# A change to a kernel

A Trainium2 kernel in raw Bass. Each change is traced through the code before it is run; then its result is given, and at the end why.

## The inputs

From the reference program:

~~~python
D_MODEL = 1024
BATCH = 1
SEQ = 256
DEPTH = 2
CHUNK = 64
N_META = 16
Q_BLOCK = 128
N_A = max(1, DEPTH // 2)
N_B = DEPTH - N_A
N_HEADS = 8
A_HEAD_DIM = D_MODEL // N_HEADS
A_KV_HEADS = 2
IDX_HEADS = 8
IDX_DIM = 64
TOPK_MAX = 256
A_Q = N_HEADS * A_HEAD_DIM
A_KV = A_KV_HEADS * A_HEAD_DIM
A_IDXQ = IDX_HEADS * IDX_DIM
A_SPLITS = [A_Q, A_Q + A_KV, A_Q + 2 * A_KV, A_Q + 2 * A_KV + A_IDXQ,
            A_Q + 2 * A_KV + A_IDXQ + IDX_DIM]
A_IN = A_Q + 2 * A_KV + A_IDXQ + IDX_DIM + IDX_HEADS
B_HEAD_DIM = D_MODEL // (2 * N_HEADS)
B_V_DIM = 2 * B_HEAD_DIM
B_Q = 2 * N_HEADS * B_HEAD_DIM
B_KV = 2 * N_HEADS * B_HEAD_DIM + N_HEADS * B_V_DIM
REL_BUCKETS = 32
REL_MAX_DIST = 128
D_FF = 2816
CONV_W = 3
EPS = 1e-6
NEG_INF = -1e30
FAR_CHUNK = 1 << 30
N_A_2 = DEPTH // 2
N_B_2 = DEPTH - N_A_2
GMLP_BLOCK = 128
GATE_DIM = 2 * D_MODEL
A_GROUPS = 8
A_GROUP_DIM = GATE_DIM // A_GROUPS
B_HEADS = 8
QK_NOPE = 128
QK_ROPE = 64
V_HEAD = 128
Q_LORA = 384
KV_LORA = 256
def setup_inputs(seed=0):
    out = dict(first_inputs(seed))
    for name, value in second_inputs(seed + 1).items():
        if name != "x":
            out[name + "_2"] = value
    return out
def setup_inputs(seed=0):
    import zlib
    import numpy as np
    out = dict(_drawn_inputs(seed))
    spreads = {}
    factors = {'qn_a': 3.452,
     'kn_a': 3.548,
     'lam_q1': 8.0,
     'conv_b': 4.437,
     'a_ln_v_g_2': 6.651,
     'a_ln_v_b_2': 8.0,
     'b_q_norm_g_2': 8.0,
     'kv_src_norm_g_2': 5.405,
     'kv_a_norm_g_2': 4.799}
    for name, (base, spread) in spreads.items():
        noise = np.random.default_rng([zlib.crc32(name.encode()), seed]).standard_normal(out[name].shape)
        drawn = base * np.exp(spread * noise) if base else spread * noise
        out[name] = __import__('jax').numpy.asarray(drawn.astype(out[name].dtype))
    for name, factor in factors.items():
        out[name] = (out[name] * factor).astype(out[name].dtype)
    return out
~~~

## The kernel

This version passes the check below. Parts that the changes do not touch are left out, as marked.

~~~python
import numpy as np
import concourse.bass as bass
from concourse import mybir
from contextlib import ExitStack
F32 = mybir.dt.float32
F32R = mybir.dt.float32r
I32 = mybir.dt.int32
ALU = mybir.AluOpType
ACT = mybir.ActivationFunctionType
AX = mybir.AxisListType
P = 128
D = 1024
DT = D // P
META = 16
T = META + 256
# ... lines 16 to 114 left out
def build(nc, x, meta, table, w_in_a, w_o_a, w_kv_b, w_q_b, w_o_b, w_up, w_down, a_w_in, a_w_s,
          a_b_s, a_w_out, b_w_q_a, b_w_q_b, b_w_o, kv_w_a, kv_w_b, mlp_w1, mlp_w2, positions,
          vecs, lams, consts, onehot, out):
    with ExitStack() as ctx:
        def sb(name, shape, dt=F32):
            return ctx.enter_context(nc.sbuf_tensor(name, shape, dt))
        def sem(name):
            return ctx.enter_context(nc.semaphore(name))
# ... lines 123 to 130 left out
        vbuf = sb("vbuf", [P, 5248])
        skew = sb("skew", [P, 3200])
# ... lines 133 to 173 left out
        S = {k: sem(k) for k in (
# ... lines 175 to 179 left out
        raw_loaded = [sem(f"raw_loaded{i}") for i in range(R)]
        steps = {"dve": 0, "pool": 0}
        def done(eng, ins, which):
            steps[which] += 1
            ins.then_inc(S[which + "_step"], 1)
            eng.wait_ge(S[which + "_step"], steps[which])
# ... lines 186 to 198 left out
                    return full(w_in_a, 2112, 8)
                c = 1536 + P * (j - 1) if j < 5 else 1024 + P * (j - 6) if j < 10 else P * (j - 10)
                return full(w_in_a, c)
            if name in ("wo_a", "wo_b", "wo_c"):
                w = {"wo_a": w_o_a, "wo_b": w_o_b, "wo_c": b_w_o}[name]
                return full(w, P * j, i_per=4 * P)
            if name in ("up0", "up1"):
                return full(w_up[int(name[-1])], P * (j // 2) + DFF * (j % 2), i_per=2 * P)
            if name in ("down0", "down1"):
                m, b = divmod(j, 3)
                return full(w_down[int(name[-1])], P * m, kk=min(8, FT - 8 * b), k0=8 * b, i_per=4 * P)
            if name == "kvb":
                kind, c = TILES_B[j]
                if kind == "q":
                    return full(w_q_b, P * c)
                return full(w_kv_b, P * (c if kind == "k" else 8 + c))
            if name == "gv":
                c, b = divmod(j, 4)
                return [((k, k + 1, 0, 512), kt(a_w_in, 2 * b + k, 2 * b + k + 1, GATE + 512 * c, 512))
                        for k in range(2)]
            if name == "gu":
                return full(a_w_in, P * j)
            if name == "gout":
                m, b = divmod(j, 2)
                return full(a_w_out, P * m, k0=8 * b, i_per=4 * P)
            if name in ("mlp0", "mlp1"):
                return full(mlp_w1[int(name[-1])], P * j, i_per=4 * P)
            if name in ("mlpd0", "mlpd1"):
                m, b = divmod(j, 4)
                return full(mlp_w2[int(name[-1])], P * m, k0=8 * b, i_per=4 * P)
            if name == "kva":
                if j < 2:
                    return full(kv_w_a, P * j)
                return [((0, 8, 0, 64), kt(kv_w_a, 0, 8, KVL, ROPE)),
                        ((0, 8, 64, 128), kt(kv_w_a, 0, 8, KVL, ROPE))]
            if name == "qa":
                return full(b_w_q_a, P * j)
            wkv = kv_w_b.rearrange("(k p) (h c) -> p k h c", p=P, h=H)
            kind, j = BLOCKS_C[j]
            if kind in "nv":
                o = 0 if kind == "n" else NOPE
                return [((k, k + 1, 0, 512), wkv[:, k, 4 * j:4 * j + 4, o:o + P]) for k in range(2)]
            wq = b_w_q_b.rearrange("(k p) (h c) -> p k h c", p=P, h=H)
            if kind == "q":
                return [((3 * a, 3 * a + 3, 0, P), wq[:, :, 2 * j + a, 0:P]) for a in range(2)]
            return [((3 * a, 3 * a + 3, 0, P), [wq[:, k, 4 * j + 2 * a:4 * j + 2 * a + 2,
                                                   NOPE:NOPE + ROPE] for k in range(3)])
                    for a in range(2)]
        h_flat = h[:, :, :].rearrange("p n t -> p (n t)")
        xh_flat = xh[:, :, :].rearrange("p n t -> p (n t)")
        xl_flat = xl[:, :, :].rearrange("p n t -> p (n t)")
        def seg(buf, i, per, off, stride, lo, hi):
            if i is None:
                return buf[:, off * stride + lo:off * stride + hi]
            return buf[:, bass.ds(i * (per * stride) + off * stride + lo, hi - lo)]
        def vcol(name, i, per, off):
            return vec[:, col(i, per, VC[name] + off)]
        def ring(off, n, width=T):
            return scr[:, off:off + n * width].rearrange("p (n t) -> p n t", n=n)
        u_ring, c_ring = ring(0, 4), ring(1088, 4)
        qi, ki, wi = ring(0, 4), None, None
        qi = vbuf[:, 0:1088].rearrange("p (n t) -> p n t", n=4)
        ki, wi = vbuf[:, 1088:1360], vbuf[:, 1360:1632]
        vr_a = vbuf[:, 1632:2176].rearrange("p (n t) -> p n t", n=2)
        vn_a = vbuf[:, 2176:2944].rearrange("p (t c) -> p t c", t=3)
        score = qk[:, 10:12, :]
        ident_r = wide_h[:, 4352:4480]
        keep = wide_h[:, 4480:5024].rearrange("p (q t) -> p q t", q=2)
        wn, best = of[:, 0:16], of[:, 16:24]
        sq_b = [skew[:, 2176:2448], skew[:, 2448:2720]]
        vr_b, junk_b = [skew[:, 2720:2992], acc[:, :]], skew[:, 2992:3120]
        meta_sq, meta_fac, meta_out = sq_t[:, 0:P], sq_t[:, P:2 * P], vbuf[:, 2048:2176]
        vn_b = vbuf[:, 2176:5248].rearrange("p (t c) -> p t c", t=3)
        on_b = vbuf[:, 0:2048].rearrange("p (t h c) -> p t h c", t=2, h=8)
        vv = vbuf[:, 0:4096].rearrange("p (t c) -> p t c", t=2)
        qk_flat = qk[:, :, :].rearrange("p n t -> p (n t)")
        ws_nat, ws_t, ws_sum, bs_row = (qk_flat[:, 1024 * k:1024 * (k + 1)]
                                        .rearrange("p (g c) -> p g c", g=8) for k in range(4))
        bns = fk_a
        cosb, sinb, mk = skew[:, 0:256], skew[:, 256:512], skew[:, 512:768]
# ... lines 279 to 284 stand in the diff
        c_sq = scr[:, 1280:2560].rearrange("p (n t) -> p n t", n=5)
        lg = scr[:, 0:1632].rearrange("p (r m t) -> p r m t", r=LR, m=2)
        pt = scr[:, 1632:2400].rearrange("p (r b c) -> p r b c", r=2, b=3)
        lg_m = sq_t[:, 0:256].rearrange("p (m h t) -> p m h t", m=2, h=8)
        pt_m = vbuf[:, 2048:2176].rearrange("p (h t) -> p h t", h=8)
        onehot_sb, table_sb, lam_sb = (qk_flat[:, 0:RELS], qk_flat[:, 400:408],
                                       qk_flat[:, 412:416])
        rel_sb = scr[:, 0:RELS]
        cols_late, eps_k, eps_q = cols(3), cols(6), cols(6)
        lam_prod, lam_neg, lam_e = cols(2), cols(1), cols(2)
        fkv = cols(2)
        inv_fq = fk_a[:, 24:48]
        meta_col = cols(16)
        pos_raw = skew[:, 1024:1280].bitcast(I32)
        names = ("wi_turned idx_relu rel_read idx_sc a_sq a_ssq v_turned fk_ready v_read fk_spread "
                 "kn_ready b_sq b_ssq mb_written mb_read kb_sum kb_fac qb_sum qb_fac qb_half ob_scaled "
                 "ob_hi ob_squared ob_fac vb_zeroed ws_turned ws_ready ws_summed v_normed sv_read sv_done "
                 "gp_gelu gp_prod gp_hi gp_lo c_ssq c_sqd c_hi c_lo kp_copied swapped fkv_ready "
                 "fkv_spread rotated hg_ready fk_sum fq_sum ln_var ln_rstd rot_ang rot_sin q_zeroed "
                 "idx_used ob_sum skew_masked").split()
        (wi_turned, idx_relu, rel_read, idx_sc, a_sq, a_ssq, v_turned, fk_ready, v_read, fk_spread,
         kn_ready, b_sq, b_ssq, mb_written, mb_read, kb_sum, kb_fac, qb_sum, qb_fac, qb_half, ob_scaled,
         ob_hi, ob_squared, ob_fac, vb_zeroed, ws_turned, ws_ready, ws_summed, v_normed, sv_read, sv_done,
         gp_gelu, gp_prod, gp_hi, gp_lo, c_ssq, c_sqd, c_hi, c_lo, kp_copied, swapped, fkv_ready,
         fkv_spread, rotated, hg_ready, fk_sum, fq_sum, ln_var, ln_rstd, rot_ang, rot_sin, q_zeroed,
         idx_used, ob_sum, skew_masked) = [sem(k) for k in names]
# ... lines 311 to 316 stand in the diff
        x_kept, x_squared = sem("x_kept"), sem("x_squared")
        last_squared, out_scaled = sem("last_squared"), sem("out_scaled")
        x_loaded = {tt: sem(f"x_loaded_{tt}") for tt in "ABM"}
        late_params = sem("late_params")
        keep_ready, bias_ready, fq_negated, roots_ready = [sem(k) for k in "keep_ready bias_ready fq_negated roots_ready".split()]
        ffn = {k: sem(f"ffn_{k}") for k in ("cin", "ca", "cd", "silu", "gated", "hi", "lo")}
        mlp = {k: sem(f"mlp_{k}") for k in ("hi", "sq", "lo")}
        def fac(buf, r, tt):
            return buf[:, 3 * r + tt:3 * r + tt + 1]
        def facs(buf, r0, n, tt):
            return buf[:, 3 * r0 + tt:3 * (r0 + n - 1) + tt + 1:3]
        att_sems = [sem("att_" + k) for k in (
            "products logits exps probs turned copied outputs out_hi out_lo "
            "meta_products meta_logits meta_exps meta_probs meta_turned meta_copied meta_outputs "
            "meta_out_hi meta_out_lo meta_even meta_read").split()]
        class Att:
            def __init__(self, name, maps, base, meta, fq):
                self.name, self.maps, self.base, self.meta, self.fq = name, maps, base, meta, fq
                self.ob = {"a": 0, "b": 8, "c": 8}[name]
                self.units = [(hh, qt) for qt in "AB" for hh in range(H)]
                if name == "b":
                    self.units = [(hh, qt) for hh in range(H) for qt in "AB"]
                if name == "c":
                    self.units = [(2 * i + e, qt) for i in range(4) for qt in "AB" for e in range(2)]
                (self.qk, self.l, self.e, self.p, self.t, self.pt, self.pv, self.oh,
                 self.ol, self.mq, self.ml, self.me, self.mp, self.mt, self.mpt, self.mpv,
                 self.mo0, self.mo, self.meven, self.mread) = att_sems
            def keys(self, qt):
                lo = META if self.name == "c" else 0
                return lo, TOK[qt][1]
            def blocks(self, qt):
                own = {"A": ["A"], "B": ["A", "B"]}[qt]
                return own if self.name == "c" else own + ["M"]
        def half_heads(att, buf, r0, tt=None):
            v = buf[:, 0:24 * att.maps].rearrange("p (m x) -> p m x", m=att.maps)
            if tt is None:
                return v[:, :, 3 * r0:3 * (r0 + 4)]
            return v[:, :, 3 * r0 + tt:3 * (r0 + 3) + tt + 1:3]
        def half_columns(att, n):
            return neg_half[:, 0:att.maps * n].rearrange("p (m x) -> p m x", m=att.maps)
        att_a, att_b, att_c = Att("a", 1, 0, 0, 1), Att("b", 2, 16, 1, 4),\
            Att("c", 1, 32, 2, 4)
        ssq_bank = misc[2]
        def att_done(eng, att):
            eng.wait_ge(att.ol, att.ob + 8)
            if att.name == "a":
                eng.wait_ge(att.mo, att.meta + 1)
        SKEW_IN = 16 * P // SHIFTS
        INDEX = {6: [0, 1], 7: [2, 3, 4], 8: [5, 6, 7], 9: [8, 9], 10: [10, 11], 11: [12, 13],
                 12: [14, 15]}
        def INDEX_BANK(n):
            return misc[n % 3] if n < 8 else misc[n % 2]
        FIRST_BLOCKS = {1: [0], 6: [1], 7: [2]}
        def first_raw(n):
            raw = w_raw[:, n % R, :]
            if n > 0:
                return raw, lambda buf: buf[:, n % R, :]
            raw = raw.rearrange("p (k m) -> p k m", k=8)[:, :, 0:64].unsqueeze(2)
            return (raw.to_broadcast([P, 8, 2, 64]),
                    lambda buf: buf[:, 0, :].rearrange("p (k e m) -> p k e m", k=8, e=2))
        LG_B, TP_B, MB_B, SUM_B = stream[0:2], misc[2], misc[0], misc[3]
        def pv_b(u):
            bk = stream[3] if u in (12, 13) else misc[1]
            return bk[:, P * (u % 2):P * (u % 2 + 1)]
        def lg_b(u):
            if u in (12, 14):
                return [stream[2][:, 144 * m:144 * (m + 1)] for m in range(2)]
            return LG_B
        def query_b(hh, m):
            return qk[:, 4 * (hh // 2 % 2) + 2 * m + hh % 2, :]
        def lg_banks(att, u):
            return {"a": LG_BANK[u % 2], "b": lg_b(u), "c": [misc[u % 2]]}[att.name]
        def tp_bank(att, v):
            return misc[2] if att.name == "c" else TP_BANK[v % 2]
        def bank_c(e):
            return stream[2 + e % 2]
        TURNED_C = misc[3]
        def tiles_before(e, keys):
            return sum((kind == "n") == keys for kind, _, _ in TILES_C[:e])
        def mb_before(item):
# ... lines 397 to 400 left out
        def out_columns(q, half):
            return vbuf[:, 1024 * q + 512 * half:1024 * q + 512 * (half + 1)]
# ... lines 403 to 413 left out
        bias_a = {"A": vbuf[:, 0:8 * 144].rearrange("p (h x) -> p h x", h=8),
                  "B": vbuf[:, 2944:2944 + 8 * T].rearrange("p (h x) -> p h x", h=8)}
# ... lines 416 to 464 left out
        def _(pe):
# ... lines 466 to 1004 left out
                product(s, None, g, **from_x(s, META))
                if g >= 1:
                    spatial(g - 1)
            spatial(15)
            down("gout", META, GT, 256, gp_lo, 0)
            up("mlp0", META)
            down("mlpd0", META, F2T, 256, mlp["lo"], 0)
            def latent_squares(j0, n, dst):
                for q, tt in enumerate("AB"):
                    for j in range(n):
                        ins = pe.matmul(ssq_bank[:, dst + q:dst + q + 1],
                                        c_sq[:, j0 + j, P * q:P * (q + 1)], ones[:, 0:1],
                                        start=j == 0, stop=j == n - 1)
                ins.then_inc(c_ssq, 1)
            s = ST["kva"]
            for g in range(3):
                product(s, None, g, **from_x(s, META))
                if g == 0:
                    stat_sums(6, META)
                if g == 1:
                    rb_sums(6, META)
            s = ST["qa"]
            for g in range(3):
                product(s, None, g, **from_xb(s, META))
                if g == 0:
                    pe.wait_ge(c_sqd, 2)
                    latent_squares(0, 2, 0)
                    pe.wait_ge(kp_copied, 1)
                    pe.matmul(misc[0][:, 0:256], swap, kp_raw, start=True, stop=True)\
                        .then_inc(swapped, 1)
                if g == 1:
                    pe.wait_ge(fkv_ready, 1)
                    spread(misc[1], lambda tt: fkv[:, TT[tt]:TT[tt] + 1], "AB", META)\
                        .then_inc(fkv_spread, 1)
            s = ST["cq"]
            def free_c(e):
                if e < 2:
                    pe.wait_ge(S["tile_read"], s.t0 - 1 + e)
                elif TILES_C[e - 2][0] == "n":
                    pe.wait_ge(c_keys, tiles_before(e - 1, True))
                else:
                    pe.wait_ge(S["tile_read"], s.t0 + tiles_before(e - 1, False))
            def block_c(b, halves=(0, 1)):
                kind, c = BLOCKS_C[b]
                slot = (s.n0 + b) % R
                pe.wait_ge(S["lo_ready"], s.n0 + b + 1)
                for half in halves if kind in "nv" else (0,):
                    e = TILES_C.index((kind, c, half))
                    free_c(e)
                    bk = bank_c(e)
                    if kind == "v":
                        tk = slice(P * half, P * (half + 1))
                        for kk in range(2):
                            w = slice(512 * kk, 512 * (kk + 1))
                            pe.matmul(bk[:, :], ckh[:, kk, tk], w_lo[:, slot, w], start=kk == 0,
                                      stop=False)
                            pe.matmul(bk[:, :], ckl[:, kk, tk], w_hi[:, slot, w], start=False,
                                      stop=False)
                            ins = pe.matmul(bk[:, :], ckh[:, kk, tk], w_hi[:, slot, w], start=False,
                                            stop=kk == 1)
                    else:
                        n, mh, ml = (2, ckh, ckl) if kind == "n" else (3, cqh, cql)
                        for k in range(2):
                            for kk in range(n):
                                o = 512 * kk + P * (2 * half + k) if kind == "n" else P * (3 * k + kk)
                                ins = mm3(bk[:, 256 * k:256 * (k + 1)], w_lo[:, slot, o:o + P],
                                          w_hi[:, slot, o:o + P], mh[:, kk, :], ml[:, kk, :],
                                          kk == 0, kk == n - 1)
                    if kind in "nv" and half == 0:
                        ins.then_inc(c_half, 1)
                    else:
                        ins.then_inc(S["block_done"], 1)
            def swap_c(c):
                pe.wait_ge(S["tile_read"], s.t0 + tiles_before(TILES_C.index(("r", c, 0)) + 1, False))
                pe.wait_ge(rotated, c + 1)
                pe.matmul(TURNED_C[:, :].rearrange("p (n t) -> p n t", n=2), swap,
                          qp[:, 2 * c:2 * c + 2, META:T], start=True, stop=True).then_inc(swapped, 1)
            def logits_c(u):
                hh, qt = att_c.units[u]
                pe.wait_ge(rotated, 2 + hh // 4)
# ... lines 1085 to 1093 stand in the diff
                    pe.wait_ge(S["tile_read"], s.t0 + 2)
                if v == 8:
                    pe.wait_ge(S["tile_read"],
                               s.t0 + tiles_before(TILES_C.index(("v", 1, 1)) + 1, False))
                if v >= 4 and v % 2 == 0:
                    pe.wait_ge(att_c.oh, att_c.ob + v // 2 - 1)
                    pe.wait_ge(att_c.ol, att_c.ob + v // 2 - 1)
                outputs(att_c, v_c, v, PV_BANK[v // 2 % 2][:, P * (v % 2):P * (v % 2 + 1)])
            pe.wait_ge(c_lo, 2)
            block_c(0)
            pe.wait_ge(c_sqd, 5)
            latent_squares(2, 3, 2)
            block_c(1)
            pe.wait_ge(c_lo, 5)
            block_c(2)
            block_c(3)
            swap_c(0)
            block_c(4)
            logits_c(0)
            logits_c(1)
            wo = ST["wo_c"]
            def heads_into(g, k0, k1):
                slot = (wo.n0 + g) % R
                for k in range(k0, k1):
                    w = slice(k * P, (k + 1) * P)
                    ins = mm2(stream[(wo.t0 + g) % R][:, :], w_lo[:, slot, w], w_hi[:, slot, w],
                              aoh[:, k, META:T], ao[:, :, k, META:T], k == 0, k == DT - 1)
                return ins
            def first_heads(g, k0, k1):
                pe.wait_ge(S["tile_read"], wo.t0)
                pe.wait_ge(att_c.ol, att_c.ob + (7 if g == 2 else 6 if k1 == 6 else 4))
                pe.wait_ge(S["lo_ready"], wo.n0 + g + 1)
                heads_into(g, k0, k1)
            for u in range(17):
                if u + 2 < 16:
                    logits_c(u + 2)
                if u < 16:
                    turn_probs(att_c, u)
                if u == 0:
                    block_c(5)
                if u == 1:
                    block_c(6, (0,))
                if u == 2:
                    block_c(6, (1,))
                    swap_c(1)
                if u == 3:
                    block_c(7)
                if u == 4:
                    block_c(8, (0,))
                if u == 5:
                    block_c(8, (1,))
                if u == 7:
                    block_c(9)
                if u in (11, 12):
                    first_heads(u - 11, 0, 4)
                if u in (14, 15):
                    first_heads(u - 14, 4, 6)
                if u >= 1:
                    outputs_c(u - 1)
            first_heads(2, 0, 6)
            pe.wait_ge(att_c.ol, att_c.ob + 8)
            for g in range(3):
                heads_into(g, 6, 8).then_inc(S["block_done"], 1)
            for g in range(3, 8):
                product(wo, None, g, **from_heads(att_c, META))
            up("mlp1", META)
            def turn_row(k):
                half = k // 4
                pe.wait_ge(hg_ready, k + 1)
                for q, tt in enumerate("AB"):
                    ins = pe.transpose(OUT_BANK[2 * half + q][:, P * (k % 4):P * (k % 4 + 1)],
                                       qk[:, k, TOK[tt][0]:TOK[tt][1]], ident)
                if k % 4 == 3:
                    ins.then_inc(S["out_turned"], 1)
            s = ST["mlpd1"]
            def hidden_ready(k):
                pe.wait_ge(mlp["lo"], F2T + k + 1)
            for g in range(8):
                product(s, None, g, lambda k: wide_h[:, 256 * k:256 * (k + 1)],
                        lambda k: wide_l[:, 256 * k:256 * (k + 1)], META, hidden_ready, F2T,
# ... lines 1174 to 1192 left out
        def _(act):
# ... lines 1194 to 1543 left out
            def evict_c(kind, c, half=0):
# ... lines 1545 to 1552 left out
                else:
                    dst = qp if kind == "r" else qk
# ... lines 1555 to 1768 left out
        def _(dve):
# ... lines 1770 to 2396 left out
                done(dve, dve.tensor_scalar(cosb, cosb, -2.0, 1.0, ALU.mult, ALU.add), "dve")
                done(dve, dve.tensor_scalar(sinb, sinb, cst[:, C_SIGN:C_SIGN + 1], None, ALU.mult),
                     "dve")
            residual_stage("mlpd0", META, straight=True, beside={0: angles, 4: finish_angles})
            def kva_after(s, i, g):
                if g == 0:
                    mean_squares(NORM["kva"], META)
                    second(s, 0)
                if g == 2:
                    norm_row(NORM["kva"], META)
                made(s, i, g)
                bk = out_of(s, g)[:, 0:256]
                if g < 2:
                    dve.tensor_copy(c_raw[:, g, :], bk).then_inc(S["tile_read"], 1)
                else:
                    done(dve, dve.tensor_tensor(kp_raw, bk, rb[:, META:T], ALU.mult), "dve")
                    dve.sem_inc(kp_copied, 1)
                    dve.sem_inc(S["tile_read"], 1)
                    scaled_eps(6, 1.0)
            def kva_late(s, i, g):
                if g < 2:
                    latent(g, ckh, ckl, g, "kv_a_g")
                if g == 0:
                    second(s, 1)
            def latent(j, hi, lo, k, name):
                dve.wait_ge(c_hi, j + 1)
                dve.scalar_tensor_tensor(lo[:, k, :], c_raw[:, j, :], vcol(name, None, 0, k),
                                         hi[:, k, :].bitcast(F32), ALU.mult, ALU.subtract)\
                   .then_inc(c_lo, 1)
            stage("kva", kva_after, kva_late)
            def qa_after(s, i, g):
                made(s, i, g)
                dve.tensor_copy(c_raw[:, 2 + g, :], out_of(s, g)[:, 0:256])\
                   .then_inc(S["tile_read"], 1)
            def qa_late(s, i, g):
                latent(2 + g, cqh, cql, g, "q_norm_g")
                if g == 0:
                    dve.wait_ge(c_ssq, 1)
                    done(dve, dve.tensor_scalar(fkv, ssq_bank[:, 0:2], 1.0 / KVL, None, ALU.mult),
                         "dve")
                    dve.tensor_tensor(fkv, fkv, e_scaled[:, 0:2], ALU.add).then_inc(fk_sum, 1)
                    rotate(kp[:, META:T], kp_raw, misc[0][:, 0:256], 1)
                if g == 2:
                    dve.wait_ge(fkv_spread, 1)
                    done(dve, dve.tensor_copy(fkb[:, 0:256], misc[1][:, 0:256]), "dve")
            def rotate(dst, src, turned, n):
                dve.wait_ge(swapped, n)
                done(dve, dve.tensor_tensor(rot2, turned, sinb, ALU.mult), "dve")
                done(dve, dve.tensor_tensor(dst, src, cosb, ALU.mult), "dve")
                dve.tensor_tensor(dst, dst, rot2, ALU.add).then_inc(rotated, 1)
                dve.wait_ge(rotated, n)
            stage("qa", qa_after, qa_late)
            s_c = ST["cq"]
            def keys_c(c, half):
                n = 2 * c + half
                if half == 0:
                    dve.wait_ge(c_half, n + 1)
                else:
                    dve.wait_ge(S["block_done"], s_c.n0 + BLOCKS_C.index(("n", c)) + 1)
                bk = bank_c(TILES_C.index(("n", c, half)))
                dve.tensor_tensor(qk[:, 8 + 2 * n:10 + 2 * n, META:T],
                                  bk[:, :].rearrange("p (n t) -> p n t", n=2),
                                  fkb[:, 0:256].unsqueeze(1).to_broadcast([P, 2, 256]),
                                  ALU.mult).then_inc(c_keys, 1)
            def rotate_pair(c):
                dve.wait_ge(swapped, 2 + c)
                dst = qp[:, 2 * c:2 * c + 2, META:T]
                row = lambda r: r.unsqueeze(1).to_broadcast([P, 2, 256])
                done(dve, dve.tensor_tensor(rot_pair, TURNED_C[:, :].rearrange("p (n t) -> p n t", n=2),
                                            row(sinb), ALU.mult), "dve")
                done(dve, dve.tensor_tensor(dst, dst, row(cosb), ALU.mult), "dve")
                dve.tensor_tensor(dst, dst, rot_pair, ALU.add).then_inc(rotated, 1)
            prep(s_c, None, 0)
            keys_c(0, 0)
            keys_c(0, 1)
            prep(s_c, None, 1)
            dve.wait_ge(fk_sum, 2)
            scaled_eps(6, 192.0)
            dve.wait_ge(c_ssq, 2)
            done(dve, dve.tensor_scalar(fq_a[:, 0:2], ssq_bank[:, 2:4], 192.0 / QL, None, ALU.mult),
# ... lines 2477 to 2482 stand in the diff
            prep(s_c, None, 4)
            dve.wait_ge(fq_ready, att_c.fq + 1)
            dve.tensor_scalar(fq_a[:, 0:2], fq_a[:, 0:2], -1.0, None, ALU.mult)\
               .then_inc(fq_negated, 1)
            dve.wait_ge(fq_negated, 1)
            def score_c(hh, qt, banks, dst, negated_top, lo, hi):
                o = P - META if qt == "A" else -META
                return dve.tensor_tensor_reduce(out=dst[:, 0, :], in0=banks[0][:, lo:hi],
                                                in1=mk[:, lo + o:hi + o],
                                                scale=fq_a[:, TT[qt]:TT[qt] + 1], scalar=3e38,
                                                op0=ALU.add, op1=ALU.min, accum_out=negated_top)
            def beside_c(u):
                if u == 3:
                    prep(s_c, None, 5)
                    keys_c(1, 0)
                if u == 4:
                    prep(s_c, None, 6)
                    keys_c(1, 1)
                if u == 5:
                    rotate_pair(1)
                if u in (6, 7):
                    prep(s_c, None, u + 1)
                if u == 9:
                    prep(s_c, None, 9)
                if u == 12:
                    prep(s_c, None, 10)
            attention(att_c, score_c, beside_c)
            residual_stage("wo_c", META)
            hidden(1)
            residual_stage("mlpd1", META, straight=True)
            dve.wait_ge(S["tile_read"], ST["mlpd1"].t0 + 8)
            dve.wait_ge(S["squares"], 8)
            dve.tensor_tensor(sq_t[:, META:T], h[:, 7, META:T], h[:, 7, META:T], ALU.mult)\
               .then_inc(last_squared, 1)
            dve.wait_ge(S["stat_sums"], 8)
            dve.tensor_scalar(ms_all[:, 24:26], misc[3][:, 0:2], 1.0 / D, EPS, ALU.mult, ALU.add)\
               .then_inc(S["mean_sq"], 1)
            dve.wait_ge(S["rnorm"], 9)
            for half in range(2):
                dve.wait_ge(S["out_turned"], half + 1)
                dve.tensor_scalar(out_columns(1, half), OUT_BANK[2 * half + 1][:, :], rcol(8, 1), None,
                                  ALU.mult).then_inc(out_scaled, 1)
_INS = ["x", "meta_tokens", "rel_table", "w_in_a", "w_o_a", "w_kv_b", "w_q_b", "w_o_b", "w_up",
        "w_down", "a_w_in_2", "a_w_s_2", "a_b_s_2", "a_w_out_2", "b_w_q_a_2", "b_w_q_b_2",
        "b_w_o_2", "kv_w_a_2", "kv_w_b_2", "mlp_w1_2", "mlp_w2_2", "positions_2"]
_DROP = {"x", "w_in_a", "w_o_a", "w_q_b", "w_o_b", "a_w_in_2", "a_w_s_2", "a_b_s_2", "a_w_out_2",
         "b_w_q_a_2", "b_w_q_b_2", "b_w_o_2"}
def _columns(v):
    return np.ascontiguousarray(np.asarray(v).reshape(-1, P).T)
def _constants():
    c = np.zeros((P, NCONST), np.float32)
    c[:, C_ID:C_ID + P] = np.eye(P)
    p = np.arange(P)
    c[p, C_SWAP + (p // 64) * 64 + (p % 64 + 32) % 64] = 1.0
    c[:, C_INV] = (10000.0 ** (-2.0 * (p % 32) / ROPE)).astype(np.float32)
    c[:, C_SIGN] = np.where(p % 64 < 32, -1.0, 1.0)
    c[:64, C_HS] = 1.0
    c[64:, C_HS + 1] = 1.0
    onehot = np.zeros((32, RELS), np.float32)
    for k in range(RELS):
        rel = k - REL0
        n = abs(rel)
        b = n if n < 8 else min(15, 8 + max(m for m in range(8) if n * n >= 64 * 2 ** m))
        onehot[b + (16 if rel > 0 else 0), k] = 1.0
    return c, onehot
def kernel(**inputs):
    import concourse.bacc as _bacc
    from concourse.bass_utils import run_bass_kernel_spmd as _run
    a = {k: np.asarray(v) for k, v in inputs.items()}
    two = lambda v: np.concatenate([v.reshape(-1), v.reshape(-1)])
    order = lambda v: np.ascontiguousarray(v.reshape(v.shape[:-1] + (2, FT, P)).swapaxes(-3, -2))
    parts = {"ln_attn_g": a["ln_attn_g"], "ln_ffn_g": a["ln_ffn_g"], "kv_norm_g": a["kv_norm_g"],
             "qn_a": a["qn_a"], "kn_a": a["kn_a"], "qn_b": two(a["qn_b"]), "kn_b": two(a["kn_b"]),
             "subln_b": a["subln_b"], "conv_w": order(a["conv_w"]), "conv_b": order(a["conv_b"]),
             "norm_mix_g": a["norm_mix_g_2"], "norm_mlp_g": a["norm_mlp_g_2"],
             "kv_src_g": a["kv_src_norm_g_2"], "kv_a_g": a["kv_a_norm_g_2"],
             "q_norm_g": a["b_q_norm_g_2"], "final_g": a["final_norm_g_2"],
             "ln_v_g": a["a_ln_v_g_2"], "ln_v_b": a["a_ln_v_b_2"]}
    assert list(parts) == list(VC)
    vecs = np.concatenate([_columns(v) for v in parts.values()], axis=1)
# ... lines 2563 to 2565 left out
    arrays.update(vecs=vecs, lams=lams, consts=consts, onehot=onehot)
# ... lines 2567 to 2580 left out
~~~

## The check

Each version is built for the chip and then run in the instruction-level simulator with its race detector on. The run must end, and the outputs must be finite and agree with the reference within bounds. A version can fail by a data race, a semaphore race, a deadlock, NaN or inf, wrong values, a read of memory that it has not written, or a refusal by the build. The simulator fills memory that was never written with NaN and refuses most reads of bytes that still belong to an earlier tile.

## Change 1, to the kernel above

~~~diff
--- before.py
+++ after.py
@@ -279,6 +279,7 @@
         rot1, rot2 = skew[:, 768:1024], skew[:, 1024:1280]
         rot_pair = skew[:, 1024:1536].rearrange("p (n t) -> p n t", n=2)
         kp_raw, kp, fkb = skew[:, 1280:1536], skew[:, 1536:1808], skew[:, 1808:2080]
+        kp_odd = vbuf[:, 2304:2576]
         qp = skew[:, 2080:3168].rearrange("p (n t) -> p n t", n=4)
         vn_c = vbuf[:, 0:2048].rearrange("p (t c) -> p t c", t=2)
         c_raw = scr[:, 0:1280].rearrange("p (n t) -> p n t", n=5)
@@ -311,6 +312,7 @@
         fq_ready, half_added = sem("fq_ready"), sem("half_added")
         meta_pair = sem("meta_pair")
         c_half, c_keys = sem("c_half"), sem("c_keys")
+        kp_parted = sem("kp_parted")
         om_squared, om_summed, om_mean, om_fac, om_spread, om_copied, om_scaled, om_hi, om_lo = [
             sem(k) for k in ("om_squared om_summed om_mean om_fac om_spread om_copied om_scaled "
                              "om_hi om_lo").split()]
@@ -1085,9 +1087,9 @@
                 pe.wait_ge(c_keys, 2 * (hh // 4) + 2)
                 pe.wait_ge(S["tile_read"],
                            s.t0 + tiles_before(TILES_C.index(("q", hh // 2, 0)) + 1, False))
-                e = 64 * (hh % 2)
+                pe.wait_ge(kp_parted, 1)
                 logits(att_c, lambda hh, m: [(qk[:, hh, :], qk[:, 8 + hh, :]),
-                                             (qp[e:e + 64, hh // 2, :], kp[e:e + 64, :])], u)
+                                             (qp[:, hh // 2, :], kp_odd if hh % 2 else kp)], u)
             v_c = lambda hh, bl: vn_c[:, TT[bl], P * hh:P * (hh + 1)]
             def outputs_c(v):
                 if v == 0:
@@ -2477,6 +2479,9 @@
                  "dve")
             dve.tensor_tensor(fq_a[:, 0:2], fq_a[:, 0:2], e_scaled[:, 0:2], ALU.add)\
                .then_inc(fq_sum, 1)
+            dve.tensor_copy(kp_odd[64:P, META:T], kp[64:P, META:T])
+            dve.memset(kp_odd[0:64, META:T], 0.0)
+            dve.memset(kp[64:P, META:T], 0.0).then_inc(kp_parted, 1)
             prep(s_c, None, 2)
             prep(s_c, None, 3)
             rotate_pair(0)
~~~

### Trace

1. Hunks in order.
 - `kp_odd = vbuf[:, 2304:2576]`: 272 fp32 columns, a new view and no new allocation.
 - `kp_parted`: one new semaphore.
 - `logits_c`: adds `pe.wait_ge(kp_parted, 1)`. The rotary operands change from 64 partitions at `e` to all 128, with `kp_odd` for odd heads.
 - DVE, after the `fq_sum` add: a copy of `kp[64:P]` to `kp_odd[64:P]`, a memset of `kp_odd[0:64]`, and a memset of `kp[64:P]` carrying the only increment.

2. Is the arithmetic preserved? The "kva" loader for j=2 fetches the rope columns twice, into 0:64 and 64:128, so both halves of `kp` hold the same rotated key.
 - Even head 0: qp upper × 0 + qp lower × key equals the old sum.
 - Odd head 1: lower × 0 + upper × key.
 - Last head 7: `qp[:, 3, :]` with `kp_odd`.
 `rotate_pair` writes all 128 partitions of `qp`, and `wait_ge(rotated, 2 + hh // 4)` covers both heads of a tile. The zeros therefore meet finite numbers, and the values match.

3. Are columns 0:16 of `kp_odd` read unwritten? `keys` returns lo = META for "c", `blocks` omits "M", and the copy and memset fill META:T in both partition halves. Every key column used is written.

4. Does `kp_odd` overlap a live buffer? `vn_c` and `out_columns` end at 2048, and `meta_out` and `pt_m` end at 2176. `vv` covers 0:4096 and `vn_b` 2176:5248, but they belong to stages before "kva". The gMLP readers finish before the mixing outputs that feed mlp0, kva and qa, whose results DVE has waited for. Left-out lines may define further views; the printed ones leave 2304:2576 free.

5. Is an operand illegal? Starts 0 and 64 are quadrant boundaries, everything is fp32 in SBUF, and the copy has a single input, so the two-input hang in the Trainium skill's VectorE page does not arise. The product becomes K=128 with both operands at partition 0. Legal as printed.

6. Does the new wait cycle? DVE reaches the trio after `c_ssq` 2, which PE raises in `latent_squares(2, 3, 2)`, before block_c(1). PE asks for `kp_parted` at logits_c(0), after block_c(4). The trio waits on nothing, and prep 2, 3 and `rotate_pair(0)` follow it. The count 1 is reached once, by one increment. No cycle and no ambiguous increment.

7. Is the copy's read of `kp` safe? `rotate` ends with `.then_inc(rotated, 1)` and `dve.wait_ge(rotated, n)` with n = 1, so `kp` is complete before the copy. That side closes.

8. Is the later overwrite ordered with the copy? The sequence is copy (reads `kp[64:P, 16:272]`), memset of `kp_odd[0:64]`, then memset of `kp[64:P, 16:272]`. Nothing waits between them and the copy has no increment. The last memset overwrites exactly the 64 × 256 elements that the copy reads. Only issue order on the DVE queue separates them.

9. Is issue order enough? The Trainium skill's VectorE page describes a drain between operations, but says it is not a data-visibility fence, and asks for a semaphore on a same-engine read after write. By its held model, start quadrants 2, 0, 2 on the outputs make each memset held, which favours the silicon. The page calls that a model, and it gives the detector no edge. Printed lines keep explicit DVE self-waits for comparable reuse: `dve.wait_ge(fk_sum, 2)` stands before `scaled_eps(6, 192.0)` rewrites `e_scaled`, and `rotate` waits on its last add before `rot2` is reused.

10. Does PE see the first two writes? `kp_parted` is posted by the third instruction. Odd head u=1 reads `kp_odd`, written by instructions one and two, neither with an increment of its own. The following `prep` steps likewise name neither write. PE's view depends on in-order DVE completion; the skill gives strict FIFO queues without stating that a later increment covers earlier writes.

11. Weighing: values, space, coverage and progress hold. The exposed place is the unfenced trio, first the `kp[64:P]` read against its overwrite, then the `kp_odd` writes against PE. If the detector credits in-order DVE execution, the version passes. The surrounding self-waits suggest it may not, so a data race is the slightly likelier forecast.

Verdict before the run: it fails with a data race (chance of passing: 47 in 100).

### Result

The version failed with a data race.

~~~text
RaceCondition: Single-core race (core 0)
WRITE(skew) without proper synchronization with prior op READ(skew) which is DVE instruction #1280, but this WRITE is only synchronized with DVE instructions through #1278.
Prior Instruction I-15612 : DVE TensorCopy out=[dt.float32@vbuf_set+338192:[[5248, 64], [1, 256]]] in=[dt.float32@skew_set+206352:[[3200, 64], [1, 256]]] 
Current Instruction I-15614 : DVE Memset out=[dt.float32@skew_set+206352:[[3200, 64], [1, 256]]] mode=Const constant=0  update:S[kp_parted]++1
~~~

## Trying a fix

Step 8 found it: I-15612, DVE instruction #1280, is the copy reading `kp[64:P]` in `skew`; I-15614 is the last memset, whose DVE knowledge ends at #1278. On step 10's doubt, its uncounted `kp_odd` writes are taken to need mending too, so all three operations increment and PE waits for 3.

~~~diff
--- before.py
+++ after.py
@@ -1088,5 +1088,5 @@
                 pe.wait_ge(S["tile_read"],
                            s.t0 + tiles_before(TILES_C.index(("q", hh // 2, 0)) + 1, False))
-                pe.wait_ge(kp_parted, 1)
+                pe.wait_ge(kp_parted, 3)
                 logits(att_c, lambda hh, m: [(qk[:, hh, :], qk[:, 8 + hh, :]),
                                              (qp[:, hh // 2, :], kp_odd if hh % 2 else kp)], u)
@@ -2480,6 +2480,7 @@
             dve.tensor_tensor(fq_a[:, 0:2], fq_a[:, 0:2], e_scaled[:, 0:2], ALU.add)\
                .then_inc(fq_sum, 1)
-            dve.tensor_copy(kp_odd[64:P, META:T], kp[64:P, META:T])
-            dve.memset(kp_odd[0:64, META:T], 0.0)
+            dve.tensor_copy(kp_odd[64:P, META:T], kp[64:P, META:T]).then_inc(kp_parted, 1)
+            dve.memset(kp_odd[0:64, META:T], 0.0).then_inc(kp_parted, 1)
+            dve.wait_ge(kp_parted, 2)
             dve.memset(kp[64:P, META:T], 0.0).then_inc(kp_parted, 1)
             prep(s_c, None, 2)
~~~

The wait for 2 completes the copy before `kp[64:P]` is cleared, and PE's wait for 3 counts every write. The third increment follows the DVE wait, so neither count is ambiguous. No cycle arises, since the first two operations wait on nothing from PE's logits. The remaining risk is a left-out reader of `vbuf` 2304:2576 or a shape assumption inside the left-out `logits`; both look unlikely. Chance of passing: 86 in 100.

The patched version passed the check.

The run confirms that the patched lines satisfy the detector; the patched version was not run on a chip. The patch cures the fault and keeps the whole change. Its wait for 2 also counts the `kp_odd[0:64]` memset, an order that the reported race did not need. The text before the patch says that the `kp_odd` writes "need mending too"; that need is not proven.

## Why change 1 failed

The deciding rule comes from the message: a DVE write must be ordered after the completion of an earlier DVE read of the same bytes, and the place of both on one queue does not give that order. Before the change nothing printed overwrote `kp` after `rotate`, so its readers needed no such wait.

A chip is probably not harmed: by the held rule of the Trainium skill's VectorE page both memsets are held. That page calls it a model, and no chip run is shown.

The trace in hindsight. Step 8 decided it; step 9 rightly took the held rule as giving the detector no edge.

Step 4 leaves one view out of its list: `vn_a = vbuf[:, 2176:2944]` also covers 2304:2576. It is a value buffer of the first attention, a stage before "kva" like those of `vv` and `vn_b`, so the range is still free in the printed lines, and neither result blames it.

Step 10's words on `prep` rest on left-out lines. Its doubt about PE's view stays open: the patched version makes PE wait for all three increments, so its pass does not show whether the last one alone would do. The pass does settle the values, space and wait-cycle doubts of steps 2 to 6 in the simulator.

To carry over. When a change adds a write to bytes that an earlier operation on the same Vector queue reads, look for a wait before the write that covers the completion of the read, because this checker takes no order from the queue alone.
